# A change to a kernel

A Trainium2 kernel in raw Bass for eight cores. Each change is traced through the code before it is run; then its result is given, and at the end why.

## The inputs

From the reference program:

~~~python
D_MODEL = 1024
BATCH = 2
SEQ = 8192
DEPTH = 1
MEM_LEN = 256
EPS = 1e-6
LRU_WIDTH = 512
LRU_BLOCKS = 8
LRU_BLOCK = LRU_WIDTH // LRU_BLOCKS
CONV_WIDTH = 4
LRU_C = 8.0
MLA_HEADS = 8
QK_NOPE = 64
QK_ROPE = 32
QK_HEAD = QK_NOPE + QK_ROPE
V_DIM = 64
Q_LORA = 256
KV_LORA = 128
MLA_WIDTH = MLA_HEADS * V_DIM
ROPE_THETA = 10000.0
Q_BLOCK = 128
MIX_WIDTH = LRU_WIDTH + MLA_WIDTH
OFF_Y = LRU_WIDTH
OFF_CQ = 2 * LRU_WIDTH
OFF_CKV = OFF_CQ + Q_LORA
OFF_KR = OFF_CKV + KV_LORA
IN_COLS = OFF_KR + QK_ROPE
MEM_HEADS = 4
MEM_HEAD_DIM = 128
MEM_WIDTH = MEM_HEADS * MEM_HEAD_DIM
D_FF = 2816
FFN_CONV = 3
def setup_inputs(seed: int = 0) -> dict:
    key = jax.random.key(seed)
    ks = iter(jax.random.split(key, 40))
    f32 = jnp.float32
    def w(shape, fan_in):
        return jax.random.normal(next(ks), (DEPTH,) + shape, f32) * (fan_in ** -0.5)
    def gain(shape):
        return 1.0 + 0.05 * jax.random.normal(next(ks), (DEPTH,) + shape, f32)
    def bias(shape):
        return 0.01 * jax.random.normal(next(ks), (DEPTH,) + shape, f32)
    x = jax.random.normal(next(ks), (BATCH, SEQ, D_MODEL), f32)
    mem = jax.random.normal(next(ks), (BATCH, MEM_LEN, D_MODEL), f32)
    positions = jnp.broadcast_to(jnp.arange(SEQ, dtype=jnp.int32)[None, :], (BATCH, SEQ))
    u = jax.random.uniform(next(ks), (DEPTH, 2, LRU_WIDTH), f32, 0.9, 0.999)
    s = u ** (1.0 / LRU_C)
    lru_lambda = jnp.log(s) - jnp.log1p(-s)
    return {
        "x": x,
        "mem": mem,
        "positions": positions,
        "attn_norm": gain((D_MODEL,)),
        "w_in": w((D_MODEL, IN_COLS), D_MODEL),
        "lru_conv_w": w((2, CONV_WIDTH, LRU_WIDTH), CONV_WIDTH),
        "lru_conv_b": bias((2, LRU_WIDTH)),
        "lru_w_a": w((2, LRU_BLOCKS, LRU_BLOCK, LRU_BLOCK), LRU_BLOCK),
        "lru_b_a": bias((2, LRU_WIDTH)),
        "lru_w_i": w((2, LRU_BLOCKS, LRU_BLOCK, LRU_BLOCK), LRU_BLOCK),
        "lru_b_i": bias((2, LRU_WIDTH)),
        "lru_lambda": lru_lambda,
        "q_a_norm": gain((Q_LORA,)),
        "w_uq": w((Q_LORA, MLA_HEADS * QK_HEAD), Q_LORA),
        "kv_a_norm": gain((KV_LORA,)),
        "w_ukv": w((KV_LORA, MLA_HEADS * (QK_NOPE + V_DIM)), KV_LORA),
        "mla_q_norm": gain((QK_HEAD,)),
        "mla_k_norm": gain((QK_HEAD,)),
        "lru_out_norm": gain((LRU_WIDTH,)),
        "mla_out_norm": gain((MLA_WIDTH,)),
        "w_out": w((MIX_WIDTH, D_MODEL), MIX_WIDTH),
        "mem_attn_norm": gain((D_MODEL,)),
        "mem_norm": gain((D_MODEL,)),
        "w_mem_q": w((D_MODEL, MEM_WIDTH), D_MODEL),
        "w_mem_kv": w((D_MODEL, 2 * MEM_WIDTH), D_MODEL),
        "mem_q_norm": gain((MEM_HEAD_DIM,)),
        "mem_k_norm": gain((MEM_HEAD_DIM,)),
        "w_mem_o": w((MEM_WIDTH, D_MODEL), MEM_WIDTH),
        "ffn_norm": gain((D_MODEL,)),
        "w_up": w((D_MODEL, 2 * D_FF), D_MODEL),
        "ffn_conv_w": w((FFN_CONV, 2 * D_FF), FFN_CONV),
        "ffn_conv_b": bias((2 * D_FF,)),
        "w_down": w((D_FF, D_MODEL), D_FF),
    }
~~~

## The kernel

This version passes the check below. Parts that the changes do not touch are left out, as marked.

~~~python
import numpy as np
from contextlib import ExitStack
import concourse.bass as bass
import concourse.mybir as mybir
from concourse.bass_utils import run_bass_kernel_spmd
F32 = mybir.dt.float32
BF16 = mybir.dt.bfloat16
I32 = mybir.dt.int32
AF = mybir.ActivationFunctionType
ALU = mybir.AluOpType
EPS = 1e-6
D = 1024
# ... lines 13 to 20 left out
    def tick(self, *name):
        self.n += 1
        self.seen[name] = self.n
        return 1
# ... lines 25 to 28 left out
    def at(self, *name):
        return self.known[name] if self.known else 1
# ... lines 31 to 76 left out
def _write(CH, known, seen):
    NB = CH // 512
    NKEY = 4 * CH
    NKT = NKEY // 128
    NKB = NKEY // 512
    NOWN = CH + 2
    NTL = CH // 128
# ... lines 84 to 86 left out
        return nc.dram_tensor(name, list(shape), dt, kind="ExternalInput").ap()
# ... lines 88 to 107 left out
    with ExitStack() as st:
        ASZ = 53200
        arena = st.enter_context(nc.sbuf_tensor("arena", [128, ASZ], F32))
        psum = st.enter_context(nc.psum_tensor("psum", [128, 8 * 512], F32))
        ps = [psum[:, 512 * i:512 * (i + 1)] for i in range(8)]
        def sig(name):
            return Signal(st, nc, name, known, seen)
        regs = [[0, ASZ]]
# ... lines 116 to 124 left out
        def bf(n):
            m = (n + 1) // 2
            o = words(m)
            return arena[:, o:o + m].bitcast(BF16)[:, 0:n]
# ... lines 129 to 143 left out
        ONESF = f32(128)
# ... lines 145 to 151 left out
        NT_J = bf(D)
        NT_H = [bf(D) for _ in range(2)]
        NT_S = [f32(2) for _ in range(2)]
        POSB = [f32(512) for _ in range(2)]
        NB2 = CH // 512 + 2
        nt_end = regs[0][0]
# ... lines 158 to 165 left out
        CKVN = bf(NKEY)
        KT = [bf(NKEY)]
        kt0_end = regs[0][0]
# ... lines 169 to 176 left out
        CQN3 = bf(2 * NOWN).rearrange("p (c t) -> p c t", c=2)
        keep_end = regs[0][0]
# ... lines 179 to 200 left out
        regs[0][0] = xr_o
# ... lines 202 to 217 left out
        WQA4 = bf(2 * 8 * 128).rearrange("p (k h c) -> p k h c", k=2, h=8)
        WUKV = bf(1024)
        on_o = regs[0][0]
# ... lines 221 to 224 left out
        VV3 = [bf(NKT * 128).rearrange("p (t c) -> p t c", c=128)]
        ksq_o = regs[0][0]
        KSQ = bf(NKEY)
        kt1_o = regs[0][0]
# ... lines 229 to 231 left out
        for _ in range(2):
# ... lines 233 to 238 left out
        QAF, QE1, QE2 = (b.bitcast(F32) for b in (NT_J, NT_H[0], NT_H[1]))
        QRB = POSB[0]
        QDG = POSB[1]
# ... lines 242 to 261 left out
        WOM3 = bf(4 * D).rearrange("p (h d) -> p h d", h=4)
        regs[:] = [[kt0_end + 2 * NOWN, keep_end]]
        WOL3 = bf(4 * D).rearrange("p (c d) -> p c d", c=4)
        regs[:] = [[kt0_end, kt0_end + 2 * NOWN]]
        WMO3 = bf(4 * D).rearrange("p (h d) -> p h d", h=4)
        H1T3 = [NT_X[0], bf(8 * 512)]
        nx_o = nt_o + D
        H1T3[0] = arena[:, nx_o:nx_o + 2 * D].bitcast(BF16)
        H1T3 = [x.rearrange("p (k t) -> p k t", k=8) for x in H1T3]
        regs[:] = [[kt0_end + 2 * NOWN, keep_end]]
        DRB = [f32(512) for _ in range(2)]
        DRD = [f32(512) for _ in range(2)]
        posb_o = nt_end - 1024
        OMT3 = [arena[:, posb_o:posb_o + 1024], GBC]
        OMT3 = [x.bitcast(BF16).rearrange("p (h t) -> p h t", h=4) for x in OMT3]
        regs[:] = [[oc_o, oc_o + 1024]]
        DPT3 = [bf(1024).rearrange("p (m t) -> p m t", m=2) for _ in range(2)]
        DSQ = [SQO[:, 512 * i:512 * i + 512] for i in range(2)]
        regs[:] = [[kt1_o, qt_end]]
# ... lines 281 to 297 stand in the diff
        pp_in, gbc_in, wmkv_in, wuq_in, wukv_in = (sig(n) for n in ("pp_in", "gbc_in", "wmkv_in", "wuq_in", "wukv_in"))
        x_in = [sig("x_in%d" % i) for i in range(2)]
        pos_in = [sig("pos_in%d" % i) for i in range(1)]
        p_mm, p_out, p_act, stash, q_tab = (sig(n) for n in ("p_mm", "p_out", "p_act", "stash", "q_tab"))
# ... lines 302 to 314 left out
        qk, ex, pv, acc_out, o_rec, o_mul, side = (sig(n) for n in ("qk", "ex", "pv", "acc_out", "o_rec", "o_mul", "side"))
        bk_mm, bk_sq, bk_ss, rk, bv_mm, bq_mm, bq_w, bq_ss, bq_rb, bq_pow, bq_bc, hs_mm, hs_ex, ho_mm, ho_w = (
            sig(n) for n in ("bk_mm", "bk_sq", "bk_ss", "rk", "bv_mm", "bq_mm", "bq_w", "bq_ss", "bq_rb", "bq_pow", "bq_bc", "hs_mm", "hs_ex", "ho_mm", "ho_w"))
        on_sq, on_ss, on_g, rtok, rsum, tailr = (sig(n) for n in ("on_sq", "on_ss", "on_g", "rtok", "rsum", "tailr"))
        wol_in, wom_in, cl_mm, cm_mm, cm_add = (sig(n) for n in ("wol_in", "wom_in", "cl_mm", "cm_mm", "cm_add"))
# ... lines 320 to 330 left out
        KB = K1 + NB + 1
# ... lines 332 to 337 left out
        NL = len(wins)
# ... lines 339 to 378 left out
        nqb = len(qblocks)
        NP = CH // 1024
        NT_ALL = 8 * NP * NKT
        def side_steps(h):
            for kb in range(NKB):
                yield ("k", h, kb)
                yield ("kss", h, kb - 1) if kb else None
# ... lines 386 to 408 stand in the diff
                yield None
                yield ("ssh", h)
        def halo_steps(h):
            for j in range(hparts(h)):
                yield ("hq", h, j)
# ... lines 414 to 416 left out
            yield ("hx", h)
            yield None
            for j in range(hparts(h)):
                yield ("hp", h, j)
# ... lines 421 to 427 stand in the diff
                      13: [("mkd", 1), ("mks", 2), ("mk", 3)], 14: [("mkd", 2), ("mks", 3), ("mv", 0)], 15: [("mkd", 3), ("mv", 1)]}
            for kb in range(NKB):
                yield ("k", kb)
                if kb >= 2:
                    yield ("kss", kb - 2)
                yield from beside.get(kb, ())
            yield ("kss", NKB - 2)
            yield ("q", 0)
            yield ("kss", NKB - 1)
            yield ("rk",)
            yield from [("v", 0), ("qss", 0), ("v", 1), ("q", 1), ("qn", 0), ("v", 2), ("qss", 1), ("v", 3), ("q", 2), ("qn", 1), ("v", 4),
                        ("qss", 2), ("v", 5), ("q", 3), ("qn", 2), ("v", 6), ("qss", 3), ("v", 7), ("q", 4), ("qn", 3), ("qss", 4), ("qn", 4)]
        pre_list = list(pre_steps())
        pre_bank, pre_before = {}, {}
        for st_ in pre_list:
            if st_[0] in ("k", "v") or st_[0] == "q" and st_[1] < 3:
                n_ = len(pre_bank)
                pre_bank[st_] = n_ % 4
                pre_before[st_] = list(pre_bank)[n_ - 4] if n_ >= 4 else None
        pre_bank["q", 3], pre_bank["q", 4] = 6, 7
        def attention_steps():
            for h in range(8):
                ahead = list(side_steps(h + 1)) if h < 7 else last_side()
                if h == 0:
                    ahead = [None] * 5 + list(halo_steps(0)) + ahead
                for p in range(NP):
                    for t in range(NKT):
                        i = (h * NP + p) * NKT + t
                        Q = i // NKT
# ... lines 457 to 461 left out
                        if i >= 2:
                            yield ("pv", (i - 2) // (NP * NKT), i - 2)
                        if t == 1 and Q >= 1:
                            yield ("out", (Q - 1) // NP, Q - 1)
                        if Q >= 1 and t in (26, 30, 34, 38):
# ... lines 467 to 486 stand in the diff
                if 0 <= s < NU:
                    yield ("q", s)
                if s == -2 or 0 <= s + 1 < NTL:
                    yield ("cm", NTL if s == -2 else s + 1)
# ... lines 491 to 528 left out
            if st_[0] in ("t1", "t3"):
                cd_before["bank2", st_] = prev
                prev = st_
        side_bank = {}
        side_before = {}
# ... lines 534 to 549 stand in the diff
            else:
                pe.wait_ge(p_out.s, p_out.at("qn", nqb - 1))
        c_tiles = [(i * 128, 128) for i in range(NTL)] + [(CH, 2)]
        HS = 8 * NP * NKT - NP * NKT
        NW = len(WINS)
        E_ALL = 22 * NW
        def e_last(r):
            return (R0[r] + ROUNDS[r]) * NW - 1
        def e_steps():
            for r in range(NR + 1):
                downs = [("dn", r - 1, ti, half) for ti in range(NTL) for half in range(2)] if r else []
                ups = ROUNDS[r] * NW if r < NR else 0
# ... lines 562 to 600 left out
        def sp_program(sp):
# ... lines 602 to 616 left out
            sp.wait_ge(side.s, side.at("ssh", 7))
            sp.wait_ge(qk.s, qk.at(HS - 1))
            sp.wait_ge(pv.s, pv.at(HS - 1))
            for n, ti in enumerate([NTL] + list(range(NTL))):
                o0, rows = c_tiles[ti]
                if n >= 4:
                    sp.wait_ge(xt_in[n % 4].s, xt_in[n % 4].at(([NTL] + list(range(NTL)))[n - 4]))
                src = xo[o0:o0 + rows, :] if ti < NTL else xh[0:2, :]
                sp.dma_start(out=XT[ti][0:rows], in_=src).then_inc(xt_in[n % 4].s, xt_in[n % 4].tick16(ti))
            sp.dma_start(out=GB2, in_=gvec[1, :].partition_broadcast(128)).then_inc(gb2_in.s, gb2_in.tick16("g"))
            sp.wait_ge(qk.s, qk.at(8 * NP * NKT - 1))
# ... lines 628 to 633 left out
        def pool_program(pool):
# ... lines 635 to 641 left out
            pool.memset(ONESF, 1.0).then_inc(consts.s, consts.tick("all"))
            pool_stage_a(pool)
            end_of_stage(pool, 1)
            pool.memset(VV3[1][:, :, 64:128], 1.0).then_inc(b_init.s, b_init.tick("v", 1))
# ... lines 646 to 648 left out
            pool.memset(VV3[0][:, :, 64:128], 1.0).then_inc(b_init.s, b_init.tick("v", 0))
            pool.dma_start(out=WMQ3, in_=w_mq.rearrange("(k p) c -> p k c", p=128)).then_inc(wmq_in.s, wmq_in.tick16("w"))
            for h in range(1, 8):
                for qi in range(nqb - 1):
                    pool.wait_ge(side.s, side.at("qss", h, qi))
                    pool.tensor_tensor(out=RQ, in0=RQ, in1=NEGH[:, 0:4], op=ALU.pow).then_inc(bq_pow.s, bq_pow.tick(h, qi))
            pool.wait_ge(side.s, side.at("ssh", 7))
            pool.dma_start(out=WOL3, in_=w_out[0:512, :].rearrange("(c p) d -> p c d", p=128)).then_inc(wol_in.s, wol_in.tick16("w"))
            pool.dma_start(out=WOM3, in_=w_out[512:1024, :].rearrange("(h p) d -> p h d", p=128)).then_inc(wom_in.s, wom_in.tick16("w"))
            pool.wait_ge(cl_mm.s, cl_mm.at(NTL - 1, 1))
# ... lines 659 to 663 left out
            for r in range(NR):
# ... lines 665 to 671 left out
                pool.dma_start(out=WDNG3[r % 2][:, 0:gp, :], in_=w_dn[j0 * 128:(j0 + gp) * 128, :].rearrange("(j p) d -> p j d", p=128)).then_inc(
# ... lines 673 to 677 left out
        def pool_stage_a(pool):
# ... lines 679 to 687 left out
            for i in A_ITERS:
# ... lines 689 to 736 left out
                if i == KB - 2:
                    pool.wait_ge(pj_mm.s, pj_mm.at(KB - 1, 5))
                    for c2 in range(2):
                        pool.dma_start(out=WQA4[:, c2, :, 0:96], in_=w_uq[c2 * 128:(c2 + 1) * 128, :].rearrange("p (h c) -> p h c", h=8)).then_inc(
# ... lines 741 to 765 left out
        def pe_stage_a(pe):
# ... lines 767 to 790 left out
            for i in A_ITERS:
# ... lines 792 to 795 left out
                for u in norms(i):
# ... lines 797 to 809 left out
                    elif what == "ss":
                        n = blk(k)[3]
                        pe.wait_ge(xsq.s, xsq.at(k))
                        sq = XHSQ3 if k == KB - 1 else XSQ3
                        for kc in range(8):
                            ins = pe.matmul(bank[:, 0:n], lhsT=ONESB[:, 0:128], rhs=sq[:, kc, :], start=(kc == 0), stop=(kc == 7))
                    else:
                        pe.wait_ge(lo_sq.s, lo_sq.at(k))
                        lo, n, sq = (0, 2, HESQ3) if k == NL else (own_part(k)[0], wins[k][3], LOSQ3)
# ... lines 819 to 832 left out
        def pe_head0(pe):
            def bank_free(step):
                before = pre_before[step]
                if before:
                    what, n = before
                    done = p_act if what == "v" else p_out
                    pe.wait_ge(done.s, done.at("qb" if what == "q" else what, n))
            pe.wait_ge(ident.s, ident.at("id"))
            pe.wait_ge(wukv_in.s, wukv_in.at("w"))
            for step in pre_list:
                what = step[0]
                if what == "k":
                    c0 = step[1] * 512
                    bank_free(step)
                    pe.matmul(ps[pre_bank[step]], lhsT=WUKV[:, 0:128], rhs=CKVN[:, c0:c0 + 512], start=True, stop=True).then_inc(
                        p_mm.s, p_mm.tick(*step))
                elif what == "kss":
                    kb = step[1]
                    pe.wait_ge(p_act.s, p_act.at("k", kb))
                    pe.wait_ge(kt_rope.s, kt_rope.at("sq"))
# ... lines 853 to 862 left out
                elif what == "q":
                    qi = step[1]
                    q0, n = qblocks[qi]
# ... lines 866 to 914 left out
        def pe_stage_b(pe):
            for step in attention_steps():
                what, h = step[0], step[1]
                kt, vv3, qt = KT[h % 2], VV3[h % 2], QT[h % 2]
                if what == "qk":
                    i = step[2]
                    t, q0 = i % NKT, (i // NKT) % NP * 1024
                    if i == 0:
                        pe.wait_ge(p_out.s, p_out.at("qb", 2))
                        pe.wait_ge(p_act.s, p_act.at("v", NKT // 8 - 1))
                    elif i == NKT:
                        pe.wait_ge(p_out.s, p_out.at("qn", nqb - 1))
                    elif i % (NP * NKT) == 0:
                        pe.wait_ge(side.s, side.at("ho", h))
# ... lines 929 to 934 left out
                elif what == "pv":
                    i = step[2]
                    t, Q = i % NKT, i // NKT
                    if i == 0:
                        pe.wait_ge(b_init.s, b_init.at("v", 0))
                    if t == 0 and Q >= 1:
                        pe.wait_ge(acc_out.s, acc_out.at(Q - 1))
                    pe.wait_ge(ex.s, ex.at(i))
                    for half in range(2):
                        ins = pe.matmul(ps[4 + half], lhsT=vv3[:, t, :], rhs=PT[i % 4][:, 512 * half:512 * (half + 1)], start=(t == 0),
                                        stop=(t == NKT - 1))
                    ins.then_inc(pv.s, pv.tick(i))
                elif what == "k":
                    c0 = step[2] * 512
                    side_ready(pe, step)
                    pe.matmul(ps[6], lhsT=WUKV[:, h * 128:(h + 1) * 128], rhs=CKVN[:, c0:c0 + 512], start=True, stop=True).then_inc(
                        bk_mm.s, bk_mm.tick(h, step[2]))
                elif what == "kss":
                    kb = step[2]
                    side_ready(pe, step)
                    pe.wait_ge(bk_sq.s, bk_sq.at(h, kb))
                    for i in range(4):
                        t = kb * 4 + i
# ... lines 958 to 977 stand in the diff
                    side_ready(pe, step)
                    pe.wait_ge(bq_w.s, bq_w.at(h, qi, "sq"))
                    if qi == nqb - 1:
                        pe.matmul(ps[7][:, 0:n], lhsT=ONESB[0:96, 0:128], rhs=SQQ[0:96, 0:n], start=True, stop=True).then_inc(
                            bq_ss.s, bq_ss.tick(h, qi))
                    else:
                        for j in range(4):
# ... lines 985 to 1002 stand in the diff
                        ins.then_inc(hs_mm.s, hs_mm.tick(h))
                elif what == "hp":
# ... lines 1005 to 1024 stand in the diff
                    for j in range(8):
                        ins = pe.matmul(ps[7][:, j:j + 1], lhsT=SQO[:, j * 128:(j + 1) * 128], rhs=ONESB[:, 0:1], start=True, stop=True)
                    ins.then_inc(on_ss.s, on_ss.tick(step[2]))
                elif what == "ssh":
                    side_ready(pe, step)
                    pe.wait_ge(on_sq.s, on_sq.at("h", h))
                    pe.matmul(ps[7][0:2, 0:1], lhsT=SQH, rhs=ONESB[:, 0:1], start=True, stop=True).then_inc(on_ss.s, on_ss.tick("h", h))
        def pe_stage_d(pe):
            lastQ = 8 * NP - 1
            pe.wait_ge(wom_in.s, wom_in.at("w"))
            pe.wait_ge(wmq_in.s, wmq_in.at("w"))
            pe.wait_ge(ex.s, ex.at(8 * NP * NKT - 1))
            for b in (6, 7):
                pe.wait_ge(side.s, side.at(*last_in[b]))
            for step in cd_list:
                what = step[0]
                if what in ("cm", "o"):
                    ti = step[1]
                    o0, rows, b = tile(ti)
# ... lines 1044 to 1065 left out
                elif what in ("t1", "t3"):
                    ti = step[1]
                    rows = tile(ti)[1]
# ... lines 1069 to 1180 left out
        def act_stage_a(act):
# ... lines 1182 to 1194 left out
            for i in A_ITERS:
# ... lines 1196 to 1290 left out
                elif K1 <= k < KB:
                    n = blk(k)[3]
                    act.wait_ge(nrm_mm.s, nrm_mm.at(*(("kv", k - 1) if k == K1 else ("cq", k - 1))))
                    for c2 in range(2):
                        act.wait_ge(pj_out.s, pj_out.at(k, 4 + c2))
                        act.activation(out=CKSQ[:, c2 * 512:c2 * 512 + n], in_=CQ3[k % 2][:, c2, 0:n], func=AF.Square).then_inc(kvsq.s, kvsq.tick(k, c2))
# ... lines 1297 to 1302 left out
        def act_head0(act):
            for step in pre_list:
# ... lines 1305 to 1316 left out
                elif what == "q":
                    n = qblocks[i][1]
                    act.wait_ge(p_mm.s, p_mm.at("q", i))
                    if i >= 2:
                        act.wait_ge(p_mm.s, p_mm.at("qss", i - 2))
                    act.activation(out=SQO[0:96, 512 * (i % 2):512 * (i % 2) + n], in_=ps[pre_bank[step]][0:96, 0:n], func=AF.Square).then_inc(
                        p_act.s, p_act.tick("q", i))
                elif what == "qss":
                    n = qblocks[i][1]
                    act.wait_ge(p_mm.s, p_mm.at("qss", i))
                    if i >= 2:
                        act.wait_ge(p_out.s, p_out.at("qb", i - 2))
# ... lines 1329 to 1349 left out
        def act_stage_b(act):
            for step in attention_steps():
# ... lines 1352 to 1354 left out
                if what == "qk":
# ... lines 1356 to 1362 left out
                    act.activation(out=PT[i % 4], in_=psum[:, b:b + 1024], func=AF.Exp, scale=RK[h % 2][:, i % NKT:i % NKT + 1]).then_inc(
# ... lines 1364 to 1378 left out
        def act_stage_d(act):
# ... lines 1380 to 1403 left out
            for step in cd_list:
                what = step[0]
                if what == "end":
# ... lines 1407 to 1430 left out
                    if ti is not None:
                        rows = tile(ti)[1]
# ... lines 1433 to 1449 left out
                    if ti is not None:
                        rows = tile(ti)[1]
# ... lines 1452 to 1494 left out
            dve.tensor_scalar(out=LP[:, 20:40], in0=LP[:, 0:20], scalar1=-4.0, scalar2=None, op0=ALU.mult).then_inc(lp.s, lp.tick("half"))
# ... lines 1496 to 1507 left out
        def dve_stage_a(dve):
# ... lines 1509 to 1584 left out
            for i in A_ITERS:
# ... lines 1586 to 1602 left out
                elif K1 <= i < KB:
                    _, _, t0, n = blk(i)
                    dve.wait_ge(nrm_rb.s, nrm_rb.at("cq", i))
                    for c2 in range(2):
                        dve.scalar_tensor_tensor(out=CQN3[:, c2, t0:t0 + n], in0=CQ3[i % 2][:, c2, 0:n], scalar=ppc("gqa", c2), in1=KRB[:, 0:n],
                                                 op0=ALU.mult, op1=ALU.mult).then_inc(cqn.s, cqn.tick(i, c2))
# ... lines 1609 to 1671 left out
                if 0 <= i < NL:
                    kind, kw, t0, n = wins[i]
                    first = i == W0[kw]
# ... lines 1675 to 1721 left out
            dve.tensor_scalar(out=FC, in0=FS, scalar1=0.25, scalar2=None, op0=ALU.add).then_inc(rope.s, rope.tick("add", s))
# ... lines 1723 to 1739 left out
        def dve_head0(dve):
            r = slice(64, 96)
            dve.tensor_copy(out=KSQ[64:96, :], in_=KT[0][0:32, :]).then_inc(kt_rope.s, kt_rope.tick("sq"))
# ... lines 1743 to 1748 left out
            dve.wait_ge(kt_rope.s, kt_rope.at("sq"))
            for step in pre_list:
# ... lines 1751 to 1754 left out
                elif what == "kss" and i == NKB - 1:
                    dve.wait_ge(p_mm.s, p_mm.at("kss", i))
                    dve.tensor_scalar(out=RK[0], in0=ps[4][:, 0:NKT], scalar1=96.0 * EPS, scalar2=None, op0=ALU.add).then_inc(
# ... lines 1758 to 1771 left out
                elif what == "qn":
                    q0, n = qblocks[i]
                    rb, qt = POSB[i % 2], QT[0]
                    if i >= 1:
                        dve.wait_ge(p_out.s, p_out.at("qn", i - 1))
                    dve.wait_ge(bq_rb.s, bq_rb.at(0, i))
                    dve.tensor_tensor(out=QAF[:, 0:n], in0=ps[pre_bank["q", i]][:, 0:n], in1=rb[:, 0:n], op=ALU.mult).then_inc(
                        p_out.s, p_out.tick("qb", i))
                    dve.wait_ge(p_out.s, p_out.at("qb", i))
                    dve.tensor_scalar(out=qt[0:64, q0:q0 + n], in0=QAF[0:64, 0:n], scalar1=GQK[0:64], scalar2=None, op0=ALU.mult)
                    dve.tensor_tensor(out=QE1[r, 0:n], in0=QAF[r, 0:n], in1=TAB[r, q0:q0 + n], op=ALU.mult)
                    dve.tensor_tensor(out=QE2[r, 0:n], in0=QAF[96:128, 0:n], in1=TAB[96:128, q0:q0 + n], op=ALU.mult).then_inc(
                        bq_w.s, bq_w.tick(0, i, "e"))
                    dve.wait_ge(bq_w.s, bq_w.at(0, i, "e"))
                    dve.tensor_tensor(out=qt[r, q0:q0 + n], in0=QE1[r, 0:n], in1=QE2[r, 0:n], op=ALU.add).then_inc(
                        bq_w.s, bq_w.tick(0, i, "r"))
                    dve.wait_ge(bq_w.s, bq_w.at(0, i, "r"))
                    dve.tensor_copy(out=qt[96:128, q0:q0 + n], in_=qt[r, q0:q0 + n]).then_inc(p_out.s, p_out.tick("qn", i))
            dve.tensor_copy(out=KT[1][64:128, :], in_=KT[0][64:128, :]).then_inc(kt_rope.s, kt_rope.tick("copy"))
            dve.wait_ge(p_out.s, p_out.at("qn", nqb - 1))
        def dve_stage_b(dve):
            r = slice(64, 96)
            for step in attention_steps():
                what, h = step[0], step[1]
                kt, qt = KT[h % 2], QT[h % 2]
                if what == "out":
                    Q = step[2]
                    dve.wait_ge(pv.s, pv.at(Q * NKT + NKT - 1))
                    if Q >= 1:
                        dve.wait_ge(o_mul.s, o_mul.at(Q - 1))
                    dve.tensor_copy(out=OC, in_=psum[:, 2048:3072]).then_inc(acc_out.s, acc_out.tick(Q))
                elif what == "rec":
                    Q, c = step[2], slice(256 * step[3], 256 * step[3] + 256)
                    dve.wait_ge(acc_out.s, acc_out.at(Q))
                    dve.reciprocal(out=RB[0:64, c], in_=OC[64:128, c]).then_inc(o_rec.s, o_rec.tick(Q, step[3]))
                elif what == "mul":
                    Q = step[2]
                    q0, p0 = Q % NP * 1024, 64 * (h % 2)
                    dve.wait_ge(o_rec.s, o_rec.at(Q, 3))
                    dve.tensor_tensor(out=ON3[p0:p0 + 64, h // 2, q0:q0 + 1024], in0=OC[0:64], in1=RB[0:64], op=ALU.mult).then_inc(
                        o_mul.s, o_mul.tick(Q))
                elif what == "k":
                    c = slice(step[2] * 512, step[2] * 512 + 512)
                    dve.wait_ge(bk_mm.s, bk_mm.at(h, step[2]))
                    dve.tensor_copy(out=kt[0:64, c], in_=ps[6][0:64, :]).then_inc(side.s, side.tick(*step))
                    dve.wait_ge(side.s, side.at(*step))
                    dve.tensor_tensor(out=KSQ[0:64, c], in0=kt[0:64, c], in1=kt[0:64, c], op=ALU.mult).then_inc(bk_sq.s, bk_sq.tick(h, step[2]))
                elif what == "kss":
                    kb = step[2]
# ... lines 1821 to 1836 stand in the diff
                    qi = step[2]
# ... lines 1838 to 1844 stand in the diff
                        ins = dve.tensor_scalar(out=QDG[:, 128 * j:128 * j + 128], in0=IDF, scalar1=RQ[:, j:j + 1], scalar2=None, op0=ALU.mult)
                    ins.then_inc(bq_w.s, bq_w.tick(h, qi, "dg"))
                elif what == "qn":
                    qi = step[2]
                    q0, n = qblocks[qi]
                    if qi < nqb - 1:
                        dve.wait_ge(bq_bc.s, bq_bc.at(h, qi))
                        dve.tensor_tensor(out=QAF[:, 0:n], in0=QAF[:, 0:n], in1=ps[7][:, 0:n], op=ALU.mult).then_inc(side.s, side.tick("qb", h, qi))
                        dve.wait_ge(side.s, side.at("qb", h, qi))
                    else:
                        dve.wait_ge(bq_rb.s, bq_rb.at(h, qi))
                        dve.tensor_tensor(out=QAF[:, 0:n], in0=QAF[:, 0:n], in1=QRB[:, 0:n], op=ALU.mult).then_inc(bq_w.s, bq_w.tick(h, qi, "rb"))
                        dve.wait_ge(bq_w.s, bq_w.at(h, qi, "rb"))
                    dve.tensor_scalar(out=qt[0:64, q0:q0 + n], in0=QAF[0:64, 0:n], scalar1=GQK[0:64], scalar2=None, op0=ALU.mult)
                    dve.tensor_tensor(out=QE1[r, 0:n], in0=QAF[r, 0:n], in1=TAB[r, q0:q0 + n], op=ALU.mult)
                    dve.tensor_tensor(out=QE2[r, 0:n], in0=QAF[96:128, 0:n], in1=TAB[96:128, q0:q0 + n], op=ALU.mult).then_inc(
                        bq_w.s, bq_w.tick(h, qi, "e"))
                    dve.wait_ge(bq_w.s, bq_w.at(h, qi, "e"))
                    dve.tensor_tensor(out=qt[r, q0:q0 + n], in0=QE1[r, 0:n], in1=QE2[r, 0:n], op=ALU.add).then_inc(
                        bq_w.s, bq_w.tick(h, qi, "r"))
                    dve.wait_ge(bq_w.s, bq_w.at(h, qi, "r"))
                    done = ("qss" if qi == nqb - 1 else "qn", h, qi)
                    dve.tensor_copy(out=qt[96:128, q0:q0 + n], in_=qt[r, q0:q0 + n]).then_inc(side.s, side.tick(*done))
                    dve.wait_ge(side.s, side.at(*done))
                elif what == "hs":
                    dve.wait_ge(hs_mm.s, hs_mm.at(h))
                    dve.wait_ge(rk.s, rk.at(h))
                    for q in range(2):
                        ins = dve.tensor_tensor(out=PHS.rearrange("p (t q) -> p t q", q=2)[:, :, q],
                                                in0=ps[7][:, 0:2 * NKT].rearrange("p (t q) -> p t q", q=2)[:, :, q], in1=RK[h % 2], op=ALU.mult)
                    ins.then_inc(side.s, side.tick("hq", h, 0))
                elif what == "ho":
                    p0 = 64 * (h % 2)
                    dve.wait_ge(ho_mm.s, ho_mm.at(h))
                    dve.tensor_copy(out=OCH, in_=ps[6][:, 0:2]).then_inc(side.s, side.tick("hp", h, 0))
                    dve.wait_ge(side.s, side.at("hp", h, 0))
                    dve.reciprocal(out=OCR[0:64], in_=OCH[64:128]).then_inc(ho_w.s, ho_w.tick(h))
# ... lines 1882 to 1895 stand in the diff
                        dve.wait_ge(on_ss.s, on_ss.at(Q - 1 if Q % NP else Q - NP - 1))
                    squares(dve, h // 2, Q)
                elif what == "ssq":
                    Q = step[2]
                    token_sums(dve, h // 2, Q, ps[7], side, step)
                elif what == "sqh":
# ... lines 1902 to 1904 left out
                    dve.wait_ge(side.s, side.at("ho", h))
# ... lines 1906 to 1908 left out
                elif what == "ssh":
                    dve.wait_ge(on_ss.s, on_ss.at("h", h))
                    s2 = SST[0:2, NTL:NTL + 1]
                    if h == 1:
                        dve.tensor_copy(out=s2, in_=ps[7][0:2, 0:1]).then_inc(side.s, side.tick(*step))
                    else:
                        dve.wait_ge(side.s, side.at("ssh", h - 2))
                        dve.tensor_tensor(out=s2, in0=s2, in1=ps[7][0:2, 0:1], op=ALU.add).then_inc(side.s, side.tick(*step))
        def squares(dve, c, Q):
            on = ON3[:, c, Q % NP * 1024:Q % NP * 1024 + 1024]
            dve.wait_ge(o_mul.s, o_mul.at(Q))
            dve.tensor_tensor(out=SQO, in0=on, in1=on, op=ALU.mult).then_inc(on_sq.s, on_sq.tick(Q))
            dve.wait_ge(on_sq.s, on_sq.at(Q))
            dve.tensor_scalar(out=on, in0=on, scalar1=ppc("gmla", c), scalar2=None, op0=ALU.mult).then_inc(on_g.s, on_g.tick(Q))
        def token_sums(dve, c, Q, bank, done, key):
            p0 = Q % NP * 8
            dve.wait_ge(on_ss.s, on_ss.at(Q))
            if c == 0:
                dve.tensor_copy(out=SST[:, p0:p0 + 8], in_=bank[:, 0:8]).then_inc(done.s, done.tick(*key))
            else:
                dve.wait_ge(side.s, side.at("ssq", 2 * c - 1, Q - 2 * NP))
                dve.tensor_tensor(out=SST[:, p0:p0 + 8], in0=SST[:, p0:p0 + 8], in1=bank[:, 0:8], op=ALU.add).then_inc(done.s, done.tick(*key))
        def dve_stage_d(dve):
            lastQ = 8 * NP - 1
            def scaled(ti, rs, root, out, gb, ready):
                rows = tile(ti)[1]
# ... lines 1935 to 1937 left out
            for step in cd_list:
# ... lines 1939 to 1944 left out
                elif what == "lastsq":
                    dve.wait_ge(on_ss.s, on_ss.at(lastQ - 1)) if NP > 1 else None
# ... lines 1947 to 1949 left out
                elif what == "end":
# ... lines 1951 to 1977 left out
                    if cm is not None:
                        rows = tile(cm)[1]
                        part = "halo" if cm == NTL else "first" if cm < NTL - 8 else "last"
                        dve.wait_ge(rtok.s, rtok.at(part))
                        for half in range(2):
                            x = XT[cm][0:rows, half * 512:(half + 1) * 512]
                            dve.wait_ge(side.s, side.at("cl", 7, cm, half))
# ... lines 1985 to 1987 left out
                    if ti is not None:
                        o0, rows, b = tile(ti)
# ... lines 1990 to 1993 left out
                        dve.tensor_copy(out=out, in_=ps[2].bitcast(BF16).rearrange("p (k t) -> p k t", k=8)[:, :, 0:rows]).then_inc(
# ... lines 1995 to 2003 left out
                    if o is not None:
                        rows = tile(o)[1]
                        for half in range(2):
                            x = XT[o][0:rows, half * 512:(half + 1) * 512]
                            dve.wait_ge(dm_mm.s, dm_mm.at(o, half))
                            dve.tensor_tensor(out=x, in0=x, in1=ps[half][0:rows, :], op=ALU.add).then_inc(d_add.s, d_add.tick(o, half))
# ... lines 2010 to 2015 left out
        def dve_stage_e(dve):
            def gate(r, jj, w, it):
# ... lines 2018 to 2022 left out
                dve.tensor_tensor(out=ACTT3[r % 2][:, jj, t0:t0 + n], in0=ECG[it % 3][:, 0:n], in1=ECU[it % 3][:, 0:n], op=ALU.mult).then_inc(
# ... lines 2024 to 2070 left out
def _cols(v, rows=128):
# ... lines 2072 to 2124 left out
        for ct in range(4):
# ... lines 2126 to 2176 left out
    B, SEQ, _ = inputs["x"].shape
    CH = SEQ // 4
    if CH not in _NC_CACHE:
# ... lines 2180 to 2188 left out
~~~

## The check

Each version is built for the chip and then run in the instruction-level simulator with its race detector on. The run must end, and the outputs must be finite and agree with the reference within bounds. A version can fail by a data race, a semaphore race, a deadlock, NaN or inf, wrong values, a read of memory that it has not written, or a refusal by the build. The simulator fills memory that was never written with NaN and refuses most reads of bytes that still belong to an earlier tile.

## Change 1, to the kernel above

~~~diff
--- before.py
+++ after.py
@@ -281,17 +281,15 @@
         HNT3 = bf(8 * NOWN).rearrange("p (k t) -> p k t", k=8)
         GB2 = f32(D)
         GB3 = f32(D)
-        ROUNDS = [4, 4, 4, 4, 4, 2]
-        GP = 4
+        ROUNDS = [5, 5, 5, 5, 2]
+        GP = 5
         NR = len(ROUNDS)
         R0 = [sum(ROUNDS[:r]) for r in range(NR)]
         regs[:] = [[on_o, on_o + 2 * NOWN]]
         WUP4 = [bf(8 * 2 * 128).rearrange("p (k s c) -> p k s c", k=8, s=2) for _ in range(3)]
-        regs[:] = [[kt0_end, keep_end], [kt1_o + 4 * NOWN, ASZ], [keep_end, on_o]]
-        ACTT3 = [bf(GP * CH).rearrange("p (j t) -> p j t", j=GP)]
-        WDNG3 = [bf(GP * D).rearrange("p (j d) -> p j d", j=GP)]
-        ACTT3.append(bf(GP * CH).rearrange("p (j t) -> p j t", j=GP))
-        WDNG3.append(bf(GP * D).rearrange("p (j d) -> p j d", j=GP))
+        regs[:] = [[kt0_end, keep_end], [kt1_o + 4 * NOWN, ASZ], [keep_end, on_o], [nt_end - 2564, nt_end]]
+        ACTT3 = [bf(GP * CH).rearrange("p (j t) -> p j t", j=GP) for _ in range(2)]
+        WDNG3 = [bf(GP * D).rearrange("p (j d) -> p j d", j=GP) for _ in range(2)]
         ECG = [NT_X[0][:, 0:512], NT_X[0][:, 512:1024], GBC[:, 0:512]]
         ECU = [NT_X[1][:, 0:512], NT_X[1][:, 512:1024], GBC[:, 512:1024]]
         stage_end = sig("stage_end")
@@ -386,23 +384,24 @@
             yield None
             yield ("kss", h, NKB - 1)
             yield ("rk", h)
-            for vb in range(NKT // 8):
-                yield ("v", h, vb)
-                if h > 1:
-                    yield None
-            for qi in range(nqb):
-                yield ("q", h, qi)
-                if qi < nqb - 1:
-                    yield from [None] * (3 if h > 1 else 2)
-                    yield ("qss", h, qi)
-                    yield from [None] * (3 if h > 1 else 2)
-                    yield ("qb", h, qi)
-                    yield None
-                    yield ("qn", h, qi)
-                else:
-                    yield None
-                    yield ("qss", h, qi)
-                    yield ("qn", h, qi)
+            for qi in range(nqb - 1):
+                for c2 in range(2):
+                    yield ("q", h, qi, c2)
+                for part in range(2):
+                    yield ("v", h, 2 * qi, part)
+                yield None
+                yield ("qss", h, qi)
+                for part in range(2):
+                    yield ("v", h, 2 * qi + 1, part)
+                yield None
+                for part in range(2):
+                    yield ("qb", h, qi, part)
+                yield ("qn", h, qi)
+            for c2 in range(2):
+                yield ("q", h, nqb - 1, c2)
+            yield None
+            yield ("qss", h, nqb - 1)
+            yield ("qn", h, nqb - 1)
             yield from halo_steps(h)
             if h % 2:
                 yield ("sqh", h)
@@ -421,7 +420,7 @@
             yield None
             yield ("ho", h)
         def hparts(h):
-            return 8 if h else 4
+            return 4 if h == 0 else 6 if h == 1 else 14
         def pre_steps():
             beside = {0: [("mn", 0), ("mn", 1)], 3: [("mh", 0)], 5: [("mh", 1)], 6: [("mt", 0)], 8: [("mt", 1)],
                       10: [("mk", 0)], 11: [("mks", 0), ("mk", 1)], 12: [("mkd", 0), ("mks", 1), ("mk", 2)],
@@ -467,20 +466,19 @@
                             yield ("rec", (Q - 1) // NP, Q - 1, (t - 26) // 4)
                         if Q >= 1 and t == 41:
                             yield ("mul", (Q - 1) // NP, Q - 1)
-                        if Q >= 1 and (Q - 1) // NP % 2 and t in (43, 45):
-                            yield ("sq" if t == 43 else "ssq", (Q - 1) // NP, Q - 1)
+                        if Q >= 1 and (Q - 1) // NP % 2 and t in (45, 47):
+                            yield ("sq" if t == 45 else "ssq", (Q - 1) // NP, Q - 1)
                 for u in ahead:
                     if u:
                         yield u
             for i in (NT_ALL - 2, NT_ALL - 1):
                 yield ("pv", 7, i)
         def last_side():
-            order = [(NTL, 0), (NTL, 1)] + [(ti, half) for ti in range(NTL) for half in range(2)]
-            room = 2 * NKT * NP // 2
+            order = [(ti, half, part) for ti in [NTL] + list(range(NTL)) for half in range(2) for part in range(2)]
             steps = [None] * (NP * NKT)
             first = NKT // 4
-            for n, (ti, half) in enumerate(order):
-                steps[first + n * (NP * NKT - first - 2) // len(order)] = ("cl", 7, ti, half)
+            for n, step in enumerate(order):
+                steps[first + n * (NP * NKT - first - 2) // len(order)] = ("cl", 7) + step
             return steps
         def cd_steps():
             for s in range(-2, NU + 7):
@@ -534,16 +532,18 @@
         last_in = {6: None, 7: None}
         for step in attention_steps():
             what = step[0]
-            if what in ("k", "q") or (what == "hp" and step[2] == 0) or (what == "v" and step[2] % 2 == 0):
+            if what in ("q", "v", "qb", "cl") and step[-1]:
+                continue
+            if what in ("k", "q") or (what == "hp" and step[2] == 0) or (what == "v" and step[2] % 2):
                 side_bank[step] = 6
             elif what in ("cl", "ssq", "ssh"):
                 side_bank[step] = 6 + (what != "cl" or step[3])
-            elif what in ("kss", "qss", "qb") or (what == "hq" and step[2] == 0) or what == "v":
+            elif what in ("kss", "qss", "qb", "v") or (what == "hq" and step[2] == 0):
                 side_bank[step] = 7
             else:
                 continue
             side_before[step] = last_in[side_bank[step]]
-            last_in[side_bank[step]] = step
+            last_in[side_bank[step]] = step[:-1] if what in ("q", "v", "qb", "cl") else step
         def side_ready(pe, step):
             if side_before[step]:
                 pe.wait_ge(side.s, side.at(*side_before[step]))
@@ -958,20 +958,23 @@
                         ins = pe.matmul(ps[7][:, i:i + 1], lhsT=KSQ[0:96, t * 128:(t + 1) * 128], rhs=ONESB[0:96, 0:1], start=True, stop=True)
                     ins.then_inc(bk_ss.s, bk_ss.tick(h, kb))
                 elif what == "v":
-                    vb = step[2]
-                    side_ready(pe, step)
-                    for i in range(8):
+                    _, _, vb, part = step
+                    if part == 0:
+                        side_ready(pe, step)
+                    for i in range(4 * part, 4 * part + 4):
                         t = vb * 8 + i
-                        ins = pe.matmul(ps[side_bank[step]][:, i * 64:(i + 1) * 64], lhsT=CKVN[:, t * 128:(t + 1) * 128],
+                        ins = pe.matmul(ps[7 - vb % 2][:, i * 64:(i + 1) * 64], lhsT=CKVN[:, t * 128:(t + 1) * 128],
                                         rhs=WUKV[:, h * 128 + 64:h * 128 + 128], start=True, stop=True)
-                    ins.then_inc(bv_mm.s, bv_mm.tick(h, vb))
+                    if part:
+                        ins.then_inc(bv_mm.s, bv_mm.tick(h, vb))
                 elif what == "q":
-                    qi = step[2]
+                    _, _, qi, c2 = step
                     q0, n = qblocks[qi]
-                    side_ready(pe, step)
-                    for c2 in range(2):
-                        ins = pe.matmul(ps[6][:, 0:n], lhsT=WQA4[:, c2, h, :], rhs=CQN3[:, c2, q0:q0 + n], start=(c2 == 0), stop=(c2 == 1))
-                    ins.then_inc(bq_mm.s, bq_mm.tick(h, qi))
+                    if c2 == 0:
+                        side_ready(pe, step)
+                    ins = pe.matmul(ps[6][:, 0:n], lhsT=WQA4[:, c2, h, :], rhs=CQN3[:, c2, q0:q0 + n], start=(c2 == 0), stop=(c2 == 1))
+                    if c2:
+                        ins.then_inc(bq_mm.s, bq_mm.tick(h, qi))
                 elif what == "qss":
                     qi = step[2]
                     n = qblocks[qi][1]
@@ -985,18 +988,20 @@
                             ins = pe.matmul(ps[7][:, j:j + 1], lhsT=SQQ[0:96, j * 128:(j + 1) * 128], rhs=ONESB[0:96, 0:1], start=True, stop=True)
                         ins.then_inc(bq_ss.s, bq_ss.tick(h, qi))
                 elif what == "qb":
-                    qi = step[2]
-                    side_ready(pe, step)
-                    pe.wait_ge(bq_w.s, bq_w.at(h, qi, "dg"))
-                    pe.matmul(ps[7], lhsT=ONESF, rhs=QDG, start=True, stop=True).then_inc(bq_bc.s, bq_bc.tick(h, qi))
+                    _, _, qi, part = step
+                    if part == 0:
+                        side_ready(pe, step)
+                        pe.wait_ge(bq_w.s, bq_w.at(h, qi, "dg"))
+                    ins = pe.matmul(ps[7][:, 256 * part:256 * part + 256], lhsT=ONESF, rhs=QDG[:, 256 * part:256 * part + 256], start=True, stop=True)
+                    if part:
+                        ins.then_inc(bq_bc.s, bq_bc.tick(h, qi))
                 elif what == "hq":
                     if step[2] == 0:
                         side_ready(pe, step)
                         if h:
                             pe.wait_ge(side.s, side.at("qss", h, nqb - 1))
                             pe.wait_ge(kt_rope.s, kt_rope.at("copy"))
-                    HB = NKT // hparts(h)
-                    for t in range(step[2] * HB, (step[2] + 1) * HB):
+                    for t in range(step[2] * NKT // hparts(h), (step[2] + 1) * NKT // hparts(h)):
                         ins = pe.matmul(ps[7][:, 2 * t:2 * t + 2], lhsT=kt[:, t * 128:(t + 1) * 128], rhs=qt[:, CH:CH + 2],
                                         start=True, stop=True)
                     if step[2] == hparts(h) - 1:
@@ -1005,20 +1010,21 @@
                     if step[2] == 0:
                         side_ready(pe, step)
                         pe.wait_ge(hs_ex.s, hs_ex.at(h))
-                    HB = NKT // hparts(h)
-                    for t in range(step[2] * HB, (step[2] + 1) * HB):
+                    for t in range(step[2] * NKT // hparts(h), (step[2] + 1) * NKT // hparts(h)):
                         ins = pe.matmul(ps[6][:, 0:2], lhsT=vv3[:, t, :], rhs=PH[:, 2 * t:2 * t + 2], start=(t == 0), stop=(t == NKT - 1))
                     if step[2] == hparts(h) - 1:
                         ins.then_inc(ho_mm.s, ho_mm.tick(h))
                 elif what == "cl":
-                    _, _, ti, half = step
+                    _, _, ti, half, part = step
                     o0, rows = c_tiles[ti]
-                    pe.wait_ge(wol_in.s, wol_in.at("w"))
-                    side_ready(pe, step)
-                    for ct in range(4):
-                        ins = pe.matmul(ps[side_bank[step]][0:rows, :], lhsT=MIXL3[:, ct, o0:o0 + rows], rhs=WOL3[:, ct, half * 512:(half + 1) * 512],
+                    if part == 0:
+                        pe.wait_ge(wol_in.s, wol_in.at("w"))
+                        side_ready(pe, step)
+                    for ct in (2 * part, 2 * part + 1):
+                        ins = pe.matmul(ps[6 + half][0:rows, :], lhsT=MIXL3[:, ct, o0:o0 + rows], rhs=WOL3[:, ct, half * 512:(half + 1) * 512],
                                         start=(ct == 0), stop=(ct == 3))
-                    ins.then_inc(cl_mm.s, cl_mm.tick(ti, half))
+                    if part:
+                        ins.then_inc(cl_mm.s, cl_mm.tick(ti, half))
                 elif what == "ssq":
                     side_ready(pe, step)
                     pe.wait_ge(on_sq.s, on_sq.at(step[2]))
@@ -1821,16 +1827,16 @@
                     dve.wait_ge(bk_ss.s, bk_ss.at(h, kb))
                     dve.tensor_scalar(out=RK[h % 2][:, 4 * kb:4 * kb + 4], in0=ps[7][:, 0:4], scalar1=96.0 * EPS, scalar2=None,
                                       op0=ALU.add).then_inc(side.s, side.tick(*step))
-                elif what == "v":
+                elif what == "v" and step[3]:
                     vb = step[2]
                     dve.wait_ge(bv_mm.s, bv_mm.at(h, vb))
-                    dve.tensor_copy(out=VV3[h % 2][:, vb * 8:(vb + 1) * 8, 0:64], in_=ps[side_bank[step]].rearrange("p (t c) -> p t c", c=64)).then_inc(
-                        side.s, side.tick(*step))
-                elif what == "q":
+                    dve.tensor_copy(out=VV3[h % 2][:, vb * 8:(vb + 1) * 8, 0:64], in_=ps[7 - vb % 2].rearrange("p (t c) -> p t c", c=64)).then_inc(
+                        side.s, side.tick("v", h, vb))
+                elif what == "q" and step[3]:
                     n = qblocks[step[2]][1]
                     dve.wait_ge(bq_mm.s, bq_mm.at(h, step[2]))
-                    dve.tensor_copy(out=QAF[:, 0:n], in_=ps[6][:, 0:n]).then_inc(side.s, side.tick(*step))
-                    dve.wait_ge(side.s, side.at(*step))
+                    dve.tensor_copy(out=QAF[:, 0:n], in_=ps[6][:, 0:n]).then_inc(side.s, side.tick("q", h, step[2]))
+                    dve.wait_ge(side.s, side.at("q", h, step[2]))
                     dve.tensor_tensor(out=SQQ[0:96, 0:n], in0=QAF[0:96, 0:n], in1=QAF[0:96, 0:n], op=ALU.mult).then_inc(
                         bq_w.s, bq_w.tick(h, step[2], "sq"))
                 elif what == "qss" and step[2] < nqb - 1:
@@ -1838,7 +1844,7 @@
                     dve.wait_ge(bq_ss.s, bq_ss.at(h, qi))
                     dve.tensor_scalar(out=RQ, in0=ps[7][:, 0:4], scalar1=1.0 / 96, scalar2=EPS, op0=ALU.mult, op1=ALU.add).then_inc(
                         side.s, side.tick(*step))
-                elif what == "qb":
+                elif what == "qb" and step[3] == 0:
                     qi = step[2]
                     dve.wait_ge(bq_pow.s, bq_pow.at(h, qi))
                     for j in range(4):
@@ -1882,14 +1888,14 @@
                     dve.wait_ge(ho_w.s, ho_w.at(h))
                     dve.tensor_tensor(out=ON3[p0:p0 + 64, h // 2, CH:CH + 2], in0=OCH[0:64], in1=OCR[0:64], op=ALU.mult).then_inc(
                         side.s, side.tick(*step))
-                elif what == "cl":
-                    _, _, ti, half = step
+                elif what == "cl" and step[4]:
+                    _, _, ti, half, _ = step
                     rows = c_tiles[ti][1]
                     x = XT[ti][0:rows, half * 512:(half + 1) * 512]
                     n = 0 if ti == NTL else ti + 1
                     dve.wait_ge(xt_in[n % 4].s, xt_in[n % 4].at(ti))
                     dve.wait_ge(cl_mm.s, cl_mm.at(ti, half))
-                    dve.tensor_tensor(out=x, in0=x, in1=ps[side_bank[step]][0:rows, :], op=ALU.add).then_inc(side.s, side.tick(*step))
+                    dve.tensor_tensor(out=x, in0=x, in1=ps[6 + half][0:rows, :], op=ALU.add).then_inc(side.s, side.tick("cl", 7, ti, half))
                 elif what == "sq":
                     Q = step[2]
                     if Q > NP:
~~~

### Trace

1. Hunks in order.
 - Stage E layout: `ROUNDS` [5,5,5,5,2], `GP = 5`. `ACTT3` and `WDNG3` each become two buffers of GP 5, and the free list gains `[nt_end - 2564, nt_end]`.
 - `side_steps`: v, q and qb are split into parts and interleaved per qi, with v on alternating banks.
 - `hparts`: 4, 6, 14.
 - `attention_steps`: sq/ssq move from t=43/45 to 45/47.
 - `last_side`: cl gains a part.
 - `side_bank`: continuation parts are skipped, odd vb goes to bank 6, and `last_in` is stored without the part.
 - PE: v, q, qb, hq, hp and cl run in parts.
 - DVE: v, q, qb and cl act on one part only.

2. Sizes. SEQ = 8192 gives CH = 2048, NKEY = 8192, NKT = 64, NKB = 16, NOWN = 2050, NTL = 16, NP = 2. ON3 and the halo columns imply five query blocks: four of 512 and one of 2. `nqb - 1 = 4` agrees with the pre list, which goes to ("q", 4). The new loop emits vb = 2*qi and 2*qi+1 for qi 0..3, so vb 0..7. NKT // 8 = 8, so every V block is produced.

3. Rounds. 5·4+2 = 22, and `E_ALL = 22 * NW` agrees. D_FF = 2816 = 22·128. R0 = 0, 5, 10, 15, 20. NR = 5, so the last round has r%2 = 0. The printed users (`WDNG3[r % 2][:, 0:gp, :]`, `ACTT3[r % 2][:, jj`) index by parity and gp. Per-round waits are in omitted lines.

4. Space in stage E. One ACTT3 is 5·2048 bf16 = 5120 words and one WDNG3 is 5·1024 = 2560 words, so 2·(5120+2560) = 15360 words are needed. The old need was 2·(4096+2048) = 12288.
 The first region is kt0_end..keep_end. It holds at least what WOL3 (2048 words), DRB and DRD (2048) occupy after 2·NOWN = 4100 words, and the CQN3 tail. The new fourth region has 2564 words, which suits one 2560-word WDNG3. The total of the other regions cannot be formed, because lines 124-240 are partly absent.

5. What occupies `[nt_end - 2564, nt_end]`? Backward from nt_end: POSB 2·512 = 1024, NT_S 2·2 = 4, NT_H 2·512 = 1024, NT_J 512. The sum is 2564, so the range is exactly NT_J, NT_H, NT_S and POSB, provided each allocation is contiguous.
 Are these live in stage E? `OMT3[0]` lies on `posb_o = nt_end - 1024` and serves stage D. QAF/QE1/QE2 serve stage B. NT_J/NT_H/NT_S may serve norms in stage D (`scaled`, t1, t3).
 The stage E users are WDNG3 loads issued by Pool. `words` is not printed; if it is first fit, ACTT3[0] takes the first region that fits, and the small 2564-word region takes a WDNG3 only when the earlier ones are full.
 Which gates apply to the pool's loads? `pool.wait_ge(cl_mm.s, cl_mm.at(NTL - 1, 1))` is followed by omitted lines 659-663 and 665-671. Before the change, the WDNG3 loads lay in kt0_end..keep_end, kt1_o+..ASZ or keep_end..on_o, and some of those hold WMO3 and DRB, which are stage D data. A gate exists for some of them, but which one is not printed.

6. Can it be decided which buffer lands in the new region? The first region contains at least 4100 + the CQN3 span. CKVN is 4096 words and lies before KT[0]; CQN3 is 2·2050/2 = 2050 words and ends at keep_end. WOL3 (2048), DRB (1024) and DRD (1024) fit from kt0_end+4100 to keep_end, so the region is at least 8196 words. ACTT3[0] therefore takes 5120, leaving at least 3076.
 For the second region, kt1_o + 8200 lies in the middle of KT[1] (4096) and what follows, and extends to ASZ. In allocation order, both ACTT3 come first, then both WDNG3, and the last WDNG3[1] is the likeliest in the new region. WDNG3[1] is first loaded for r=1; its gate sits in unseen lines. The added region has exactly the size of one WDNG3 plus NT_S, so the placement is deliberate. No printed line shows a conflict.

7. Bank bookkeeping. Steps are ("v", h, vb, part), ("q", h, qi, c2), ("qb", h, qi, part) and ("cl", 7, ti, half, part). `if what in (...) and step[-1]: continue` skips part 1, so only part 0 enters `side_before`, and `side_ready` is called under `part == 0`/`c2 == 0`. `last_in` stores step[:-1]: ("v",h,vb), ("q",h,qi), ("qb",h,qi), ("cl",7,ti,half).
 The DVE ticks are `side.tick("v", h, vb)`, `side.tick("q", h, step[2])`, `side.tick("qb", h, qi)` (in qn) and `side.tick("cl", 7, ti, half)`. All names match. The stage D reads `side.at("cl", 7, cm, half)` and `side.at(*last_in[b])` match too.

8. Banks for v. `step[2] % 2` puts odd vb in 6 and even in 7, as `7 - vb % 2` does on both engines. For cl, `side_bank` is 6 + step[3], matching `6 + half`.

9. Interleaving, qi = 0: q(6) c2 0,1; v0(7) parts; qss(7); v1(6) parts; qb(7) parts; qn.
 - v0 waits on the prior bank 7 step, the last kss.
 - qss waits for side v0, then `bq_w "sq"`.
 - v1 waits on side ("q",h,0), the QAF copy out of bank 6.
 - qb waits on side qss and dg.
 The next q(qi=1) waits on v1's copy in bank 6. The next v2 on bank 7 waits on side ("qb",h,0), ticked after DVE multiplies from ps[7].

 Is QAF safe against the next q copy? The DVE runs qn(0) before q(1), and qn waits on its own final copy. SQQ for q(1) is written after DVE passed bq_bc, by which time PE finished qss(0).

10. DVE order against PE order, as a deadlock question. DVE acts for q at c2=1, v at part 1, qss, qb at part 0 and qn.
 - At q, DVE waits bq_mm, ticked by PE at q c2=1.
 - At v0 part 1 it waits bv_mm.
 - At qss it waits bq_ss. PE needs bq_w "sq", already ticked.
 - v1 part 1 waits bv_mm(1). PE's v1 needs side q, done.
 - qb part 0: DVE waits bq_pow (Pool, after side qss), then writes QDG. PE at qb part 0 waits dg.
 - qn waits bq_bc, ticked at PE part 1, with side_ready satisfied by qss.
 No cycle.

 Tick order on `side` matters, since it is a counter. All its ticks are issued by DVE in program order: q, v0, qss, v1, qb (in qn), qn. A counter tick is recorded at issue, so `at` stays monotone, provided completions are ordered. DVE is a strict FIFO by the Trainium skill's ScalarE/VectorE queue statement.

11. QDG is rewritten for qi+1 after DVE waited bq_bc(qi), whose PE increment is on the second half matmul; PE matmuls finish in program order. RQ: DVE rewrites it at qss(qi+1), after reading it for dg. Pool's pow(qi) was awaited.

 The f32 `qb` matmul in two 256-column pieces with `start=True` each clears the bits of bank 7 only; the data stay, and neither half accumulates.

12. Interleaved accumulation. q's c2=0 (start) and c2=1 accumulate in bank 6. Are other bank 6 matmuls between them? The steps are adjacent in `ahead`, and only qk/pv matmuls, in other banks, come between. cl parts are adjacent likewise, with ssq able to fall between.
 ssq is on bank 7 at t=47; cl half 1 part 0 is on bank 7, with part 1 in a later slot. If ssq(…) in head 7 lands between cl(…,1,0) and cl(…,1,1), its `start=True` matmul clears bank 7's bits, and columns 0:8 would be overwritten.

13. Check positions. `order` has 17·2·2 = 68 entries, first = 16, span 128-16-2 = 110, so slot = 16 + n·110//68. cl half 1 parts are n ≡ 2, 3 mod 4. In head 7 an out with Q-1 = 13 (h 6, even) gives no sq. Head 7's Q-1=14 (h=7, odd) runs at p=1, t=45/47, so ahead index 64+47 = 111. Head 6's Q=13 gives (Q-1)//NP = 6, even, so it is excluded at p=1.
 Slot 111: n·110//68 = 95 needs n in [58.73, 59.35), so n=59 (59·110 = 6490, //68 = 95). n=59 ≡ 3 is part 1 of half 1; n=58 is 6380//68 = 93, slot 109. So part 0 is at index 109 and part 1 at 111.

 The per-t order in lines 457-461 decides whether index u is the slot at t=47, and whether ssq precedes cl within that t. `ahead` is consumed in lines 457-461, before the printed pv/out/ssq lines. If one entry is taken per t there, part 1 at 111 is issued before ssq at the same t.

14. Test the other side: was sq moved from 43/45 to 45/47 for this? With t=45, slot 109 holds n=58, part 0, and sq has no PE matmul. With ssq at t=45, it would fall after part 0 and before part 1 (111), clearing the group. At t=47 it follows part 1. The move is exactly what avoids the split.

 ssq's `side_before` is then ("cl",7,ti,1), ticked by DVE at part 1, ahead of ssq in DVE order.

15. Other ssq placements, for odd heads' blocks during even heads h=2,4,6 (p=0, t=47, Q-1 = odd head p=1) and p=1 of odd heads. ssq on bank 7 must not sit inside an open accumulation there. v uses disjoint start/stop columns; clearing bits does not harm data. But overwriting does: ssq writes columns 0:8 of bank 7 between v part 0 and part 1, or between qb parts, or amid hq parts.
 The step list index at h=2, p=0, t=47: k/kss take indices 0-31 or so: k0,None,(k1,kss0)...; 16 pairs = 32 entries, then None, kss, rk to index about 34, given a hidden line. qi block length: 2+2+1+1+2+1+2+1 = 12. From 35 or 36, block 0 spans to 46 or 47.
 
16. Exact count. Printed lines: per kb, two yields = 32 entries (0..31); then `yield None` (line 386), kss, rk at 32, 33, 34, given that no line is hidden between the loop and it. Lines 384-385 are exactly the two loop yields preceding and are contiguous with 386, so rk = 34. q 35,36; v0 37,38; None 39; qss 40; v1 41,42; None 43; qb 44,45; qn 46. Block 1 starts at 47: q c2=0 at 47 on bank 6, c2=1 at 48, v2 at 49,50.
 At t=47 ssq (bank 7) follows q c2=0 on bank 6: no bank 7 group open. With t=45 it would fall after qb part 1 but before qn. Good.

 For p=1 in odd h: index 111. Blocks end at 34+48 = 82; q(4) 83,84; None 85; qss 86; qn 87; halo hq from 88. For h=1, 6 parts: 88-93, hidden lines, hx, None, hp. For h≥3, 14 parts: hq 88-101, then up to three hidden lines (414-416), hx, None near 102-107, hp 14 from about 105 to 118, on bank 6. ssq at 111 is on bank 7 amid hp in bank 6. PHS was read from ps[7] by DVE at hs before hp. `side_before` for ssq is the hq step, and side ("hq",h,0) ticks at hs.

17. Length: hp ending near 118-120, None, ho, then None, ssh for odd heads with sqh gives about 125, under 128, and any excess drains in `for u in ahead`. In the drained case, ssh comes before the next head's steps. For h=0's ahead: 5 + 4+~5+4+2 + side(1) with hparts(1)=6, about 20 + 88 + ~22 = 130; leftovers drain at the end of the head, before qk of head 1 at `side.at("ho", 1)`. The wait order holds.
 In the drain, ssh(1) is issued before head 1's i. Up to two lookahead qk are unaffected by a name, since hidden lines 457-461 carry them.

18. hparts integer ranges: 64·s//14 for s=0..14 covers 0..64 without a gap; 6 parts likewise. t=0 is in part 0, t=63 in the last. For hp, the open group in bank 6 across parts: does another bank 6 write intrude? ssq is bank 7 and ssh comes after. None.

19. V overwrite: v writes VV3[h%2] for the next head after the earlier head's pv finished, at step 37 rather than a later one. VV3[h%2] was last read by head h-2's pv, whose last pv(i-2) falls at t=1 of head h-1. bv_mm PE order after those pvs holds. QT and SQO/on_sq: squares at t=45 write SQO, whose prior ssq is long done, and `mul` at 41 precedes.

20. Weighing. The names, banks and group boundaries close. The riskiest new access is WDNG3 placed over NT_J..POSB, where OMT3[0] lives in stage D; its gate lies in unseen lines, and the exact 2564 words match. Next is ssq at t=47, closed by slots 109 and 111. The forecast is a pass, with residual doubt about the early weight load racing stage D.

Verdict before the run: it passes the check (chance of passing: 69 in 100).

### Result

The version passed the check. It also gave the right result on a Trainium2 chip.

## Why change 1 passed

A near version deadlocked:

~~~text
DeadlockException: Deadlock detected!
simulate(): machine quiescent with 5 timeline(s) still parked — deadlock:
  Core 0: DVE waits for PE, PE waits for DVE.
  Core 0: DVE is stuck at I-25406 (EventSemaphore, just before kernel.py:1933): s_on_ss (Sem200) is 2 and must be >= 3. PE I-5849 (Matmult, kernel.py:1032) would add 1, but comes 9 instructions after I-5840, where PE is stuck; 9 more instructions would add to it.
  Core 0: PE is stuck at I-5840 (EventSemaphore, just before kernel.py:1032): s_side (Sem183) is 163 and must be >= 165. DVE I-25407 (TensorCopy, kernel.py:1933) would add 1, but comes 1 instruction after I-25406, where DVE is stuck; 311 more instructions would add to it.
[cut]
~~~

From that version to this one:

~~~diff
--- before.py
+++ after.py
@@ -467,6 +467,6 @@
                         if Q >= 1 and t == 41:
                             yield ("mul", (Q - 1) // NP, Q - 1)
-                        if Q >= 1 and (Q - 1) // NP % 2 and t in (43, 45):
-                            yield ("sq" if t == 43 else "ssq", (Q - 1) // NP, Q - 1)
+                        if Q >= 1 and (Q - 1) // NP % 2 and t in (45, 47):
+                            yield ("sq" if t == 45 else "ssq", (Q - 1) // NP, Q - 1)
                 for u in ahead:
                     if u:
~~~

The fragile place is `ssq` between `qb` and `qn` on bank 7. In head 2 the side list index equals t: `qb` parts stand at 44 and 45, `qn` at 46. `ssq` on the PE first calls `side_ready`, and the last bank 7 step is `("qb", 3, 0)`, whose `side` count DVE adds only in `qn`. The line that keeps it right is `t in (45, 47)`: at 47 `qn` has passed on DVE.

The near version has `t in (43, 45)`. Its message fits. DVE is parked before the `tensor_copy` of `token_sums`, with `s_on_ss` 2 of 3: `ssh` of head 1 and `ssq` of Q=2 gave two, and Q=3 is the third. PE is parked at I-5840, 9 instructions before the last of the eight `ssq` matmuls, I-5849, with `s_side` 163 of 165. Count 164 is that parked `tensor_copy`, I-25407; 165 is the `qb` multiply in `qn`, behind it on DVE: the printed `side` ticks up to the copy of `("v", 3, 1)` sum to 163, and those of the whole program to 475 = 163 + 1 + 311. So each engine waits for the other.

The rule comes from the code: a step may wait only for counts that the other engine adds before it waits for that step. For head 7, `cl` parts at 109 and 111 leave `ssq` at 111 after both; t = 45 there would close a like cycle (not run). The index counts assume one side entry per t, in left-out lines.

The trace in hindsight. The forecast was right. Step 16 decided it: 44, 45, 46 and 47 recount correctly, but it never said that `qn` before `ssq` prevents a deadlock.

Step 14, "clearing the group": false; `side_ready` would park PE on `("cl", 7, ti, 1)`, added by DVE after `ssq`. The overwriting feared in steps 12 and 15 is false in the same way: PE would park before it wrote.
Step 12, "only qk/pv matmuls, in other banks, come between": false; by step 16's own indices `ssq` at 47 falls between `q` parts 47 and 48, harmlessly, since it is on bank 7.
Step 19, "rather than a later one": false; the old list put the first `v` at 35, right after `rk`, so 37 is later.
Step 16, "For h=1, 6 parts: 88-93": false; attention head 1 runs the side list of head 2, 14 parts, 88 to 101.
Step 6, "at least 8196 words": unsupported; WOL3 and DRB/DRD share one start, so the printed lines give only 4100+2048 = 6148, leaving at least 1028, not "3076".
Step 6, "in the middle of KT[1] (4096) and what follows": loose; 8200 exceeds 4096, so the point lies past KT[1].

Steps 5 and 6 rested on left-out lines; the result settles the `WDNG3` overlap doubt.

To carry over. When side work is split or moved against timed steps that share a PSUM bank, list both engines' step orders and check that the count each bank wait needs is added by an earlier step of the other engine.
